# A change to a kernel

A Trainium2 kernel in Tile. Each change is traced through the code before it is run; then its result is given, and at the end why.

## The inputs

From the reference program:

~~~python
D_MODEL = 2048
BATCH = 1
SEQ = 256
DEPTH = 1
N_BRANCH = 4
BRANCH_W = D_MODEL // 4
FOX_HEADS = 8
FOX_HD = BRANCH_W // FOX_HEADS
Q_BLOCK = 128
CONV_W = BRANCH_W
CONV_K = 31
GLA_HEADS = 4
GLA_DK = BRANCH_W // 2
GLA_DV = BRANCH_W
GLA_HK = GLA_DK // GLA_HEADS
GLA_HV = GLA_DV // GLA_HEADS
GLA_RANK = 16
GLA_TEMP = 16.0
GLA_CHUNK = 16
POOL_GROUPS = 4
POOL_GW = BRANCH_W // POOL_GROUPS
POOL_WINDOWS = (2, 4, 8, 16)
D_FF = 5632
FFN_K = 3
EPS = 1e-6
IN_SIZES = (BRANCH_W, BRANCH_W, BRANCH_W, FOX_HEADS,
            2 * CONV_W,
            GLA_DK, GLA_DK, GLA_DV, GLA_RANK, GLA_DV,
            BRANCH_W,
            N_BRANCH * D_MODEL)
D_IN = sum(IN_SIZES)
kernel_name = "hybrid_fox_conformer_gla_pool_block"
_first_inputs = setup_inputs
_narrow_inputs = setup_inputs
~~~

The reference program's inputs, by name, type and shape:

~~~text
x: float32 [1, 256, 2048]
norm1_g: float32 [1, 2048]
w_in: float32 [1, 2048, 12824]
fox_fb: float32 [1, 8]
fox_qg: float32 [1, 64]
fox_kg: float32 [1, 64]
conv_dw: float32 [1, 31, 512]
conv_db: float32 [1, 512]
conv_ln_g: float32 [1, 512]
conv_ln_b: float32 [1, 512]
gla_wa: float32 [1, 16, 256]
gla_ba: float32 [1, 256]
gla_og: float32 [1, 512]
pool_w: float32 [1, 4, 128, 128]
pool_scale: float32 [1, 512]
gate_b: float32 [1, 8192]
w_branch: float32 [1, 4, 512, 2048]
w_out: float32 [1, 2048, 2048]
norm2_g: float32 [1, 2048]
ffn_up: float32 [1, 2048, 11264]
ffn_dw: float32 [1, 3, 11264]
ffn_db: float32 [1, 11264]
ffn_down: float32 [1, 5632, 2048]
~~~

## The kernel

This version passes the check below.

~~~python
from contextlib import ExitStack
import numpy as np
import concourse.bass as bass
import concourse.tile as tile
from concourse import mybir
from concourse._compat import with_exitstack
F32 = mybir.dt.float32
F32R = mybir.dt.float32r
U8 = mybir.dt.uint8
AF = mybir.ActivationFunctionType
ALU = mybir.AluOpType
AX = mybir.AxisListType
PSUM = bass.MemoryType.PSUM
P = 128
S = 256
NT = 2
D = 2048
KT = D // P
BW = 512
NB = 4
DFF = 5632
NPAIR = DFF // BW
FH, FD = 8, 64
GH = 4
CK = 31
EPS = 1e-6
C_FOX, W_FOX = 0, 1544
C_CZ = 1544
C_GQ, C_GK = 2568, 2824
C_GV, W_GLA = 3080, 1040
C_PZ = 4120
C_GT = 4632
LEVELS = (64, 32, 16, 8, 4, 2, 1)
NEG = -1e30
LOAD = 4 * BW
WR = 3
DOWN = (3, 3, 2, 3)
WINDOWS = (2, 4, 8, 16)
K_ID = 0
K_T = 128
K_TLO = K_T + 7 * 128
K_TUP = K_TLO + 128
K_M = K_TUP + 128
K_CB = K_M + 7 * 128
K_RC = K_CB + 256
K_SEL = K_RC + 64
K_MS = K_SEL + 1024
K_ALL = K_MS + 2
def shape_constants():
    c = np.zeros((P, K_ALL), np.float32)
    u = np.arange(P)[:, None]
    t = np.arange(P)[None, :]
    c[:, K_ID : K_ID + P] = u == t
    for i, h in enumerate(LEVELS):
        same = u // h == t // h
        up = (t // h) % 2 == 1
        c[:, K_T + i * P : K_T + (i + 1) * P] = same & np.where(up, u <= t, u > t)
        c[:, K_M + i * P : K_M + (i + 1) * P] = (u // (2 * h) == t // (2 * h)) & ((u // h) % 2 == 0) & up
    c[:, K_TLO : K_TLO + P] = u > t
    c[:, K_TUP : K_TUP + P] = u <= t
    c[:, K_CB + P : K_CB + 2 * P] = np.where(t <= u, 0.0, NEG)
    for g, w in enumerate(WINDOWS):
        c[:, K_RC + 16 * g : K_RC + 16 * (g + 1)] = 1.0 / np.minimum(np.arange(16) + 1, w)
    for h in range(FH):
        for r in (h, FH + h):
            r += 64 * (h % 2)
            c[r, K_SEL + h * P : K_SEL + (h + 1) * P] = 1.0
    for b in (0, 64):
        c[b : b + 8, K_MS + 1] = 1.0
        c[b + 8 : b + 16, K_MS] = 1.0
        c[b + 8 : b + 16, K_MS + 1] = -1.0
    return c
@with_exitstack
def layer(ctx, tc, a):
    nc = tc.nc
    V, A, T = nc.vector, nc.scalar, nc.tensor
    w_in = a["w_in"][0]
    w_out = a["w_out"][0]
    w_branch = a["w_branch"][0]
    ffn_up = a["ffn_up"][0]
    ffn_down = a["ffn_down"][0]
    cst = ctx.enter_context(tc.tile_pool(name="cst", bufs=1))
    wp = ctx.enter_context(tc.tile_pool(name="wp", bufs=3))
    ap_ = ctx.enter_context(tc.tile_pool(name="act", bufs=4))
    accp = ctx.enter_context(tc.tile_pool(name="accp", bufs=4, space=PSUM))
    tpp = ctx.enter_context(tc.tile_pool(name="tpp", bufs=2, space=PSUM))
    mxp = ctx.enter_context(tc.tile_pool(name="mxp", bufs=2, space=PSUM))
    ident = cst.tile([P, P], F32, name="ident")
    A.dma_start(out=ident, in_=a["consts"][:, K_ID : K_ID + P])
    ones = cst.tile([P, P], F32, name="ones")
    V.memset(ones, 1.0)
    vecT = cst.tile([P, 5, P], F32, name="vecT")
    bg = []
    credit = [0.0]
    def pump(ns):
        credit[0] += ns
        while bg and credit[0] > 0:
            try:
                credit[0] -= next(bg[0])
            except StopIteration:
                bg.pop(0)
        if not bg:
            credit[0] = 0.0
    later = []
    def step(ns):
        if later:
            later.pop(0)()
        else:
            pump(ns)
    def flush():
        while later:
            later.pop(0)()
    def drain():
        while bg:
            for _ in bg[0]:
                pass
            bg.pop(0)
        credit[0] = 0.0
    def wtile(name, dt, ks, n, size, bufs=None):
        w = wp.tile([P, size], dt, name=name, bufs=bufs)
        return w[:, : ks * n].rearrange("p (j n) -> p j n", j=ks)
    def units(src, c0, n, nk, ks, ahead):
        for k0 in range(0, nk, ks):
            if k0 % ahead == 0:
                m = min(ahead, nk - k0)
                raw = wtile("wr", F32, m, n, LOAD, WR)
                nc.sync.dma_start(
                    out=raw,
                    in_=src[k0 * P : (k0 + m) * P, c0 : c0 + n].rearrange("(j p) n -> p j n", p=P),
                )
            part = raw[:, k0 % ahead : k0 % ahead + ks]
            hi = wtile("wh", F32R, ks, n, 2 * BW)
            A.copy(out=hi, in_=part)
            lo = wtile("wl", F32R, ks, n, 2 * BW)
            V.tensor_tensor(out=lo, in0=part, in1=hi.bitcast(F32), op=ALU.subtract)
            yield k0, hi, lo
    def prod_tok(src, c0, n, stat, budget=1200.0, tail=False):
        nk = len(stat)
        acc = [accp.tile([P, 512], F32, name="acc") for _ in range(NT)]
        for k0, hi, lo in units(src, c0, n, nk, 2, LOAD // 512):
            for ts in ((0,), (1,)) if tail and k0 + 2 == nk else ((0, 1),):
                for j in range(2):
                    xh, xl = stat[k0 + j]
                    for t in ts:
                        s = slice(t * P, (t + 1) * P)
                        o = acc[t][:, :n]
                        T.matmul(o, xh[:, s], hi[:, j], start=(k0 + j == 0), stop=False)
                        T.matmul(o, xl[:, s], hi[:, j], start=False, stop=False)
                for j in range(2):
                    xh, _ = stat[k0 + j]
                    for t in ts:
                        s = slice(t * P, (t + 1) * P)
                        T.matmul(
                            acc[t][:, :n], xh[:, s], lo[:, j], start=False, stop=(k0 + j == nk - 1)
                        )
            step(budget)
        return acc
    def prod_feat(src, c0, stat, budget=1200.0, ahead=None):
        nk = len(stat)
        acc = [accp.tile([P, 512], F32, name="acc") for _ in range(2)]
        for k0, hi, lo in units(src, c0, 256, nk, 4, ahead or LOAD // 256):
            for j in range(4):
                xh, xl = stat[k0 + j]
                for f in range(2):
                    fs = slice(f * P, (f + 1) * P)
                    o = acc[f][:, :S]
                    T.matmul(o, hi[:, j, fs], xh, start=(k0 + j == 0), stop=False)
                    T.matmul(o, hi[:, j, fs], xl, start=False, stop=False)
            for j in range(4):
                xh, _ = stat[k0 + j]
                for f in range(2):
                    fs = slice(f * P, (f + 1) * P)
                    T.matmul(acc[f][:, :S], lo[:, j, fs], xh, start=False, stop=(k0 + j == nk - 1))
            step(budget)
        return [x[:, :S] for x in acc]
    def rsqrt(pool, ssq, n, scale, tag):
        v = pool.tile([P, n], F32, name=tag + "v", tag=tag + "v")
        V.tensor_scalar(v, ssq, scale, EPS, ALU.mult, ALU.add)
        r = pool.tile([P, n], F32, name=tag + "r", tag=tag + "r")
        A.activation(r, v, AF.Sqrt)
        V.reciprocal(out=r, in_=r)
        e = pool.tile([P, n], F32, name=tag + "e", tag=tag + "e")
        V.tensor_tensor(out=e, in0=v, in1=r, op=ALU.mult)
        V.tensor_tensor(out=e, in0=e, in1=r, op=ALU.mult)
        V.tensor_scalar(e, e, -0.5, 1.5, ALU.mult, ALU.add)
        V.tensor_tensor(out=r, in0=r, in1=e, op=ALU.mult)
        return r
    def split_out(hi, lo, src, scale=None):
        if scale is None:
            A.copy(out=hi, in_=src)
            V.tensor_tensor(out=lo, in0=src, in1=hi.bitcast(F32), op=ALU.subtract)
        else:
            A.activation(hi, src, AF.Identity, scale=scale)
            V.scalar_tensor_tensor(
                out=lo, in0=src, scalar=scale, in1=hi.bitcast(F32), op0=ALU.mult, op1=ALU.subtract
            )
    def act_tiles():
        return (
            ap_.tile([P, 4, S], F32R, name="ah", tag="ah"),
            ap_.tile([P, 4, S], F32R, name="al", tag="al"),
        )
    def transposed(get, scales=None, tiles=None):
        hi, lo = tiles or act_tiles()
        for b in range(2):
            pt = tpp.tile([P, 2, S], F32, name="pt")
            for i in range(2):
                for t in range(NT):
                    T.transpose(pt[:, i, t * P : (t + 1) * P], get(t, 2 * b + i), ident)
            if scales is None:
                split_out(hi[:, 2 * b : 2 * b + 2], lo[:, 2 * b : 2 * b + 2], pt)
            else:
                for i in range(2):
                    split_out(hi[:, 2 * b + i], lo[:, 2 * b + i], pt[:, i], scales[2 * b + i])
        return hi, lo
    def stationary(pairs):
        return [(hi[:, j], lo[:, j]) for hi, lo in pairs for j in range(4)]
    VEC = {}
    with ExitStack() as ph1:
        p1 = ph1.enter_context(tc.tile_pool(name="p1", bufs=1))
        gp = ph1.enter_context(tc.tile_pool(name="gp", bufs=5))
        op_ = ph1.enter_context(tc.tile_pool(name="op", bufs=2))
        rstd = cst.tile([P, NT], F32, name="rstd")
        rbc = cst.tile([P, S], F32, name="rbc")
        y = p1.tile([P, NT, D], F32, name="y")
        xin = a["x"][0].rearrange("(t p) d -> p t d", p=P)
        n1row = p1.tile([16, P], F32, name="n1row")
        A.dma_start(out=n1row, in_=a["norm1_g"][0].rearrange("(r c) -> r c", c=P))
        n1g = p1.tile([P, 16], F32, name="n1g")
        ssq = p1.tile([P, NT, 4], F32, name="ssq")
        hT = [act_tiles() for _ in range(4)]
        hS = stationary(hT)
        def make_h(q):
            qs = slice(q * BW, (q + 1) * BW)
            nc.sync.dma_start(out=y[:, :, qs], in_=xin[:, :, qs])
            if q == 0:
                pv = mxp.tile([P, 512], F32, name="mx")
                T.transpose(pv[:, :16], n1row, ident[:16, :16])
                V.tensor_copy(out=n1g, in_=pv[:, :16])
            transposed(
                lambda t, i: y[:, t, (4 * q + i) * P : (4 * q + i + 1) * P],
                [n1g[:, 4 * q + i : 4 * q + i + 1] for i in range(4)],
                hT[q],
            )
            for t in range(NT):
                sq = gp.tile([P, NT, BW], F32, name="gt")
                A.activation(sq[:, 0], y[:, t, qs], AF.Square, accum_out=ssq[:, t, q : q + 1])
        def make_rstd():
            s1 = p1.tile([P, NT], F32, name="ssq1")
            V.tensor_reduce(out=s1, in_=ssq, axis=AX.X, op=ALU.add)
            V.tensor_copy(out=rstd, in_=rsqrt(p1, s1, NT, 1.0 / D, "x"))
            for t in range(NT):
                rb = p1.tile([P, P], F32, name="rb")
                V.tensor_scalar(rb, ones, rstd[:, t : t + 1], None, ALU.mult)
                pb = mxp.tile([P, 512], F32, name="mx")
                T.matmul(pb[:, :P], rb, ident, start=True, stop=True)
                V.tensor_copy(out=rbc[:, t * P : (t + 1) * P], in_=pb[:, :P])
        def load_vectors(pool):
            vrow = pool.tile([P, 5, P], F32, name="vrow")
            def rows(name, src, tl, r0, r1):
                A.dma_start(out=vrow[r0:r1, tl, :], in_=src)
                VEC[name] = (tl, r0)
            rows("n2", a["norm2_g"][0].rearrange("(r c) -> r c", c=P), 0, 0, 16)
            rows("ps", a["pool_scale"][0].rearrange("(r c) -> r c", c=P), 0, 16, 20)
            rows("og", a["gla_og"][0].rearrange("(r c) -> r c", c=P), 0, 20, 24)
            rows("lg", a["conv_ln_g"][0].rearrange("(r c) -> r c", c=P), 0, 24, 28)
            rows("lb", a["conv_ln_b"][0].rearrange("(r c) -> r c", c=P), 0, 28, 32)
            rows("cb", a["conv_db"][0].rearrange("(r c) -> r c", c=P), 0, 32, 36)
            for r0, nm in ((36, "fox_qg"), (37, "fox_kg")):
                for i in range(2):
                    A.dma_start(out=vrow[r0 : r0 + 1, 0, i * FD : (i + 1) * FD], in_=a[nm])
            VEC["qg"], VEC["kg"] = (0, 36), (0, 37)
            rows("cw", a["conv_dw"][0].rearrange("k (r c) -> (k r) c", c=P), 1, 0, 124)
            fdw = a["ffn_dw"][0].rearrange("k (r c) -> (k r) c", c=P)
            A.dma_start(out=vrow[:, 2, :], in_=fdw[0:128])
            A.dma_start(out=vrow[:, 3, :], in_=fdw[128:256])
            A.dma_start(out=vrow[0:8, 4, :], in_=fdw[256:264])
            VEC["fw"] = (2, 0)
            rows("fb", a["ffn_db"][0].rearrange("(r c) -> r c", c=P), 4, 8, 96)
            for tl, n in ((0, 38), (1, 124), (2, 128), (3, 128), (4, 96)):
                pv = mxp.tile([P, 512], F32, name="mx")
                T.transpose(pv[:, :n], vrow[:n, tl, :], ident[:n, :n])
                V.tensor_copy(out=vecT[:, tl, :n], in_=pv[:, :n])
        def vec(name, i=0):
            tl, r0 = VEC[name]
            q = tl * P + r0 + i
            return vecT[:, q // P, q % P : q % P + 1]
        def o_tiles():
            return (
                op_.tile([P, 4, S], F32R, name="oh", tag="oh"),
                op_.tile([P, 4, S], F32R, name="ol", tag="ol"),
            )
        def z_tok(dst, c0, w, n):
            for b0 in range(0, w, n):
                m = min(n, w - b0)
                acc = prod_tok(w_in, c0 + b0, m, hS)
                for t in range(NT):
                    A.activation(
                        dst[:, t, b0 : b0 + m], acc[t][:, :m], AF.Identity, scale=rstd[:, t : t + 1]
                    )
        def z_feat(dst, c0, scale=None, ahead=None):
            acc = prod_feat(w_in, c0, hS, ahead=ahead)
            for f in range(2):
                if scale is None:
                    V.tensor_tensor(out=dst[f], in0=acc[f], in1=rbc, op=ALU.mult)
                else:
                    V.scalar_tensor_tensor(
                        out=dst[f], in0=acc[f], scalar=scale, in1=rbc, op0=ALU.mult, op1=ALU.mult
                    )
        def gates(n):
            out = []
            for d in range(4):
                bias = gp.tile([P, BW], F32, name="gb", tag="gb", bufs=3)
                col = n * D + d * BW
                nc.sync.dma_start(
                    out=bias, in_=a["gate_b"][0:1, col : col + BW].partition_broadcast(P)
                )
                acc = prod_tok(w_in, C_GT + col, BW, hS)
                g = gp.tile([P, NT, BW], F32, name="gt")
                for t in range(NT):
                    V.scalar_tensor_tensor(
                        out=g[:, t], in0=acc[t], scalar=rstd[:, t : t + 1], in1=bias,
                        op0=ALU.mult, op1=ALU.add,
                    )
                A.activation(g, g, AF.Sigmoid)
                out.append(g)
            return out
        def branch(n, g, oT, first=False, done=None):
            st = stationary([oT])
            for d in range(4):
                acc = prod_tok(w_branch[n], d * BW, BW, st)
                for t in range(NT):
                    yd = y[:, t, d * BW : (d + 1) * BW]
                    if first:
                        V.tensor_tensor(out=yd, in0=acc[t], in1=g[d][:, t], op=ALU.mult)
                    else:
                        V.tensor_tensor(out=g[d][:, t], in0=acc[t], in1=g[d][:, t], op=ALU.mult)
                        V.tensor_tensor(out=yd, in0=yd, in1=g[d][:, t], op=ALU.add)
                if done is not None:
                    done(d)
        def bcast(ap, dim, n):
            ap = ap.unsqueeze(dim)
            shape = list(ap.shape)
            shape[dim] = n
            return ap.to_broadcast(shape)
        def pool_branch(pp, pw, sA, oT):
            s0, s1 = sA
            sm = pp.tile([P, 4, S], F32, name="pmix")
            for g in range(4):
                src, dst = (s0, s1)
                for i in range(g + 1):
                    sh = 1 << i
                    V.tensor_tensor(
                        out=dst[:, 16:], in0=src[:, g, 16:] if i == 0 else src[:, 16:],
                        in1=src[:, g, 16 - sh : 16 + S - sh] if i == 0 else src[:, 16 - sh : 16 + S - sh],
                        op=ALU.add,
                    )
                    src, dst = dst, (s1 if dst is not s1 else pool_tmp)
                    yield 340
                V.tensor_tensor(
                    out=sm[:, g, 0:16], in0=src[:, 16:32], in1=rc[:, 16 * g : 16 * g + 16], op=ALU.mult
                )
                V.tensor_tensor(
                    out=sm[:, g, 0:16], in0=sm[:, g, 0:16], in1=s0[:, g, 16:32], op=ALU.subtract
                )
                V.scalar_tensor_tensor(
                    out=sm[:, g, 16:], in0=src[:, 32:], scalar=1.0 / WINDOWS[g], in1=s0[:, g, 32:],
                    op0=ALU.mult, op1=ALU.subtract,
                )
                yield 600
            for g in range(4):
                pm = mxp.tile([P, 512], F32, name="mx")
                T.matmul(pm[:, :S], pw[:, g], sm[:, g], start=True, stop=True)
                split_out(oT[0][:, g], oT[1][:, g], pm[:, :S], vec("ps", g))
                yield 340
        def conv_branch(pp, up, gt, oT):
            A.activation(gt, gt, AF.Sigmoid)
            V.tensor_tensor(out=up[:, :, CK - 1 :], in0=up[:, :, CK - 1 :], in1=gt, op=ALU.mult)
            yield 1100
            acc = pp.tile([P, 4, S], F32, name="cacc")
            for j in range(CK):
                for c in range(4):
                    if j == 0:
                        V.tensor_scalar(
                            acc[:, c], up[:, c, 0:S], vec("cw", c), vec("cb", c), ALU.mult, ALU.add
                        )
                    else:
                        V.scalar_tensor_tensor(
                            out=acc[:, c], in0=up[:, c, j : j + S], scalar=vec("cw", 4 * j + c),
                            in1=acc[:, c], op0=ALU.mult, op1=ALU.add,
                        )
                    yield 340
            nrm = pp.tile([P, NT, BW], F32, name="cnrm")
            for t in range(NT):
                pt = mxp.tile([P, 512], F32, name="mx")
                for c in range(4):
                    T.transpose(pt[:, c * P : (c + 1) * P], acc[:, c, t * P : (t + 1) * P], ident)
                st = pp.tile([P, 6], F32, name="cst6", bufs=2)
                V.bn_stats(out=st, in_=pt)
                mv = pp.tile([P, 2], F32, name="cmv", bufs=2)
                V.bn_aggr(out=mv, in_=st)
                r = rsqrt(pp, mv[:, 1:2], 1, 1.0, f"cv{t}")
                V.tensor_scalar(nrm[:, t], pt, mv[:, 0:1], r, ALU.subtract, ALU.mult)
                yield 2000
            for b in range(2):
                pt = mxp.tile([P, 512], F32, name="mx")
                ov = pp.tile([P, 2, S], F32, name="cov", bufs=2)
                for i in range(2):
                    c = 2 * b + i
                    for t in range(NT):
                        T.transpose(
                            pt[:, i * S + t * P : i * S + (t + 1) * P],
                            nrm[:, t, c * P : (c + 1) * P], ident,
                        )
                    A.activation(
                        ov[:, i], pt[:, i * S : (i + 1) * S], AF.Silu, bias=vec("lb", c), scale=vec("lg", c)
                    )
                split_out(oT[0][:, 2 * b : 2 * b + 2], oT[1][:, 2 * b : 2 * b + 2], ov)
                yield 700
        def logsig(pp, src, n, tag):
            e = pp.tile([P, n], F32, name=tag + "e")
            A.activation(e, src, AF.Abs)
            A.activation(e, e, AF.Exp, scale=-1.0)
            A.activation(e, e, AF.Ln, bias=1.0)
            return e
        def gla_branch(pp, zc, gqT, gkT, tms, msk, wab, oT):
            aug = pp.tile([32, S], F32, name="aug")
            V.memset(aug, 1.0)
            pa = mxp.tile([P, 512], F32, name="mx")
            for t in range(NT):
                T.transpose(pa[:16, t * P : (t + 1) * P], zc[:, t, 512:528], ident)
            V.tensor_copy(out=aug[0:16], in_=pa[:16, :S])
            lh = pp.tile([P, NT, 256], F32R, name="lh")
            ll = pp.tile([P, NT, 256], F32R, name="ll")
            pl = mxp.tile([P, 512], F32, name="mx")
            for t in range(NT):
                T.matmul(
                    pl[:, t * 256 : (t + 1) * 256], aug[0:17, t * P : (t + 1) * P], wab[0:17],
                    start=True, stop=True,
                )
            e = logsig(pp, pl, 512, "gl")
            la = pp.tile([P, 512], F32, name="la")
            V.tensor_scalar(la, pl, 0.0, 1.0 / 16.0, ALU.min, ALU.mult)
            V.scalar_tensor_tensor(
                out=la, in0=e, scalar=-1.0 / 16.0, in1=la, op0=ALU.mult, op1=ALU.add
            )
            split_out(lh.rearrange("p t d -> p (t d)"), ll.rearrange("p t d -> p (t d)"), la)
            yield 2500
            sr = pp.tile([P, NT, BW], F32, name="sr")
            A.activation(sr, zc[:, :, 528:1040], AF.Sigmoid)
            V.tensor_tensor(out=sr, in0=sr, in1=zc[:, :, 528:1040], op=ALU.mult)
            yield 1100
            go = pp.tile([P, NT, BW], F32, name="go")
            gss = pp.tile([P, NT * GH], F32, name="gss")
            X = pp.tile([P, 2, NT, 8, P], F32, name="gx")
            for dt in range(2):
                ds = slice(dt * P, (dt + 1) * P)
                for t in range(NT):
                    for b in range(2):
                        px = mxp.tile([P, 512], F32, name="mx")
                        if b == 0:
                            parts = ((px, tms[:, 0:512]),)
                        else:
                            parts = (
                                (px[:, 0:384], tms[:, 512:896]),
                                (px[:, 384:512], tms[:, 896 + t * P : 896 + (t + 1) * P]),
                            )
                        for o, m in parts:
                            T.matmul(o, lh[:, t, ds], m, start=True, stop=False)
                            T.matmul(o, ll[:, t, ds], m, start=False, stop=True)
                        A.activation(
                            X[:, dt, t, 4 * b : 4 * b + 4].rearrange("p l s -> p (l s)"), px, AF.Exp
                        )
                yield 300
            for li, h in enumerate(LEVELS):
                xv = X[:, :, :, li].rearrange("p d t (b u h) -> p (d t) b u h", u=2, h=h)
                for u_, src in ((1, gqT), (0, gkT)):
                    sv = src.rearrange("p d (t b u h) -> p (d t) b u h", t=NT, u=2, h=h)
                    V.tensor_tensor(
                        out=xv[:, :, :, u_], in0=xv[:, :, :, u_], in1=sv[:, :, :, u_], op=ALU.mult
                    )
                yield 700
            for t, src in ((0, gkT), (1, gqT)):
                V.tensor_tensor(
                    out=X[:, :, t, 7], in0=X[:, :, t, 7], in1=src[:, :, t * P : (t + 1) * P], op=ALU.mult
                )
            yield 700
            at = pp.tile([P, 2, 4, P], F32, name="at")
            ao = pp.tile([P, 2, 2, P], F32, name="ao")
            for li in (7, 0, 1, 2, 3, 4, 5, 6):
                for h in range(2):
                    hs = slice(h * 64, (h + 1) * 64)
                    ps = mxp.tile([P, 512], F32, name="mx")
                    for dt in range(2):
                        for t in range(NT):
                            q = 2 * dt + t
                            if li == 7:
                                l_, r_ = (x[hs, dt, t * P : (t + 1) * P] for x in (gkT, gqT))
                            else:
                                l_ = r_ = X[hs, dt, t, li]
                            T.matmul(ps[:, q * P : (q + 1) * P], l_, r_, start=True, stop=True)
                    pv_ = ps.rearrange("p (q s) -> p q s", q=4)
                    if li == 7:
                        V.tensor_tensor(out=at[:, h], in0=pv_, in1=bcast(ident, 1, 4), op=ALU.mult)
                    else:
                        V.copy_predicated(at[:, h], bcast(msk[:, li * P : (li + 1) * P], 1, 4), pv_)
                    yield 620
            for h in range(2):
                hs = slice(h * 64, (h + 1) * 64)
                ps = mxp.tile([P, 512], F32, name="mx")
                for dt in range(2):
                    T.matmul(
                        ps[:, dt * P : (dt + 1) * P], X[hs, dt, 0, 7], X[hs, dt, 1, 7], start=True, stop=True
                    )
                A.copy(out=ao[:, h], in_=ps[:, :256].rearrange("p (d s) -> p d s", d=2))
            for dt in range(2):
                po = mxp.tile([P, 512], F32, name="mx")
                for t in range(NT):
                    for h in range(2):
                        c = (2 * dt + h) * P
                        o = po[:, (2 * t + h) * P : (2 * t + h + 1) * P]
                        if t == 1:
                            T.matmul(o, ao[:, h, dt], zc[:, 0, c : c + P], start=True, stop=False)
                        T.matmul(o, at[:, h, 2 * dt + t], zc[:, t, c : c + P], start=(t == 0), stop=True)
                for t in range(NT):
                    for h in range(2):
                        q = GH * t + 2 * dt + h
                        A.activation(
                            go[:, t, (2 * dt + h) * P : (2 * dt + h + 1) * P],
                            po[:, (2 * t + h) * P : (2 * t + h + 1) * P],
                            AF.Square, accum_out=gss[:, q : q + 1],
                        )
                A.copy(
                    out=go[:, :, dt * 256 : (dt + 1) * 256], in_=po.rearrange("p (t c) -> p t c", t=NT)
                )
                yield 100
            r = rsqrt(pp, gss, NT * GH, 1.0 / P, "gr")
            for t in range(NT):
                gv = go[:, t].rearrange("p (h d) -> p h d", h=GH)
                V.tensor_tensor(
                    out=gv, in0=gv, in1=bcast(r[:, t * GH : (t + 1) * GH], 2, P), op=ALU.mult
                )
            V.tensor_tensor(out=go, in0=go, in1=sr, op=ALU.mult)
            yield 3000
            yield from o_transposed(go, oT, [vec("og", c) for c in range(4)])
        def o_transposed(src, oT, scales=None):
            for b in range(2):
                pt = mxp.tile([P, 512], F32, name="mx")
                for i in range(2):
                    for t in range(NT):
                        c = 2 * b + i
                        T.transpose(
                            pt[:, i * S + t * P : i * S + (t + 1) * P],
                            src[:, t, c * P : (c + 1) * P], ident,
                        )
                if scales is None:
                    split_out(
                        oT[0][:, 2 * b : 2 * b + 2], oT[1][:, 2 * b : 2 * b + 2],
                        pt.rearrange("p (i s) -> p i s", i=2),
                    )
                else:
                    for i in range(2):
                        c = 2 * b + i
                        split_out(oT[0][:, c], oT[1][:, c], pt[:, i * S : (i + 1) * S], scales[c])
                yield 700
        def fox_branch(pp, za, fb, sel, cb, msel, oT):
            rq = pp.tile([P, NT * 16], F32, name="fss")
            for t in range(NT):
                sq = pp.tile([P, 1024], F32, name="fsq")
                A.activation(sq, za[:, t, 0:1024], AF.Square)
                V.tensor_reduce(
                    out=rq[:, t * 16 : (t + 1) * 16], in_=sq.rearrange("p (h d) -> p h d", d=FD),
                    axis=AX.X, op=ALU.add,
                )
                yield 1200
            r = rsqrt(pp, rq, NT * 16, 1.0 / FD, "fr")
            for t in range(NT):
                zv = za[:, t, 0:1024].rearrange("p (h d) -> p h d", d=FD)
                V.tensor_tensor(
                    out=zv, in0=zv, in1=bcast(r[:, t * 16 : (t + 1) * 16], 2, FD), op=ALU.mult
                )
                yield 1200
            qs = pp.tile([P, 1], F32, name="fqs")
            V.tensor_scalar(qs, vec("qg"), vec("kg"), FD**-0.5, ALU.mult, ALU.mult)
            qkT = pp.tile([P, 4, 2, S], F32, name="fqk")
            for pr in range(4):
                pt = mxp.tile([P, 512], F32, name="mx")
                for i in range(2):
                    for t in range(NT):
                        T.transpose(
                            pt[:, i * S + t * P : i * S + (t + 1) * P],
                            za[:, t, i * 512 + pr * P : i * 512 + (pr + 1) * P], ident,
                        )
                A.activation(qkT[:, pr, 0], pt[:, 0:S], AF.Identity, scale=qs)
                V.tensor_copy(out=qkT[:, pr, 1], in_=pt[:, S : 2 * S])
                yield 340
            lf = pp.tile([P, NT, 8], F32, name="flf")
            for t in range(NT):
                V.tensor_tensor(out=lf[:, t], in0=za[:, t, 1536:1544], in1=fb, op=ALU.add)
            lff = lf.rearrange("p t h -> p (t h)")
            e = logsig(pp, lff, 16, "fl")
            V.tensor_scalar(lff, lff, 0.0, None, ALU.min)
            V.tensor_tensor(out=lff, in0=lff, in1=e, op=ALU.subtract)
            nlf = pp.tile([P, NT, P], F32, name="fnl")
            V.memset(nlf, 0.0)
            for i in (0, 8, 64, 72):
                V.tensor_scalar(nlf[:, :, i : i + 8], lf, -1.0, None, ALU.mult)
            yield 900
            pc = mxp.tile([P, 512], F32, name="mx")
            for t in range(NT):
                o = pc[:, 8 * t : 8 * t + 8]
                if t:
                    T.matmul(o, ones, lf[:, 0], start=True, stop=False)
                T.matmul(o, tri, lf[:, t], start=(t == 0), stop=True)
            ct = pp.tile([P, NT * 8], F32, name="fct")
            V.tensor_copy(out=ct, in_=pc[:, 0:16])
            pn = mxp.tile([P, 512], F32, name="mx")
            for t in range(NT):
                o = pn[:, t * P : (t + 1) * P]
                if t:
                    T.matmul(o, nlf[:, 0], ones, start=True, stop=False)
                T.matmul(o, nlf[:, t], tri, start=(t == 0), stop=True)
            ch = pp.tile([P, S], F32R, name="fch")
            V.tensor_copy(out=ch, in_=pn[:, :S])
            cm = pp.tile([P, S], F32, name="fcm")
            V.tensor_scalar(cm, ch.bitcast(F32), msel[:, 1:2], None, ALU.mult)
            cr = pp.tile([P, S], F32R, name="fcr")
            V.scalar_tensor_tensor(
                out=cr, in0=pn[:, :S], scalar=msel[:, 0:1], in1=cm, op0=ALU.mult, op1=ALU.add
            )
            yield 1200
            fo = pp.tile([P, NT, BW], F32, name="fo")
            for t in range(NT):
                w = P * (t + 1)
                for hf in range(2):
                    sc = pp.tile([P, 4, S], F32, name="fsc", bufs=2)
                    nh = 4 // (t + 1)
                    for h2 in range(t + 1):
                        ps = mxp.tile([P, 512], F32, name="mx")
                        for i in range(nh):
                            hl = h2 * nh + i
                            h = 2 * hl + hf
                            hs = slice(hf * 64, hf * 64 + 64)
                            o = ps[:, i * w : (i + 1) * w]
                            T.matmul(
                                o, qkT[hs, h // 2, 0, t * P : (t + 1) * P], qkT[hs, h // 2, 1, 0:w],
                                start=True, stop=False,
                            )
                            T.matmul(o, sel[hs, h], cr[hs, 0:w], start=False, stop=True)
                            V.scalar_tensor_tensor(
                                out=sc[:, hl, :w], in0=o, scalar=ct[:, 8 * t + h : 8 * t + h + 1],
                                in1=cb[:, S - w :], op0=ALU.add, op1=ALU.add,
                            )
                        yield 900
                    mx = pp.tile([P, 4], F32, name="fmx", bufs=2)
                    V.tensor_reduce(out=mx, in_=sc[:, :, :w], axis=AX.X, op=ALU.max)
                    V.tensor_scalar(mx, mx, -1.0, None, ALU.mult)
                    sm = pp.tile([P, 4], F32, name="fsm", bufs=2)
                    for hl in range(4):
                        A.activation(
                            sc[:, hl, :w], sc[:, hl, :w], AF.Exp, bias=mx[:, hl : hl + 1],
                            accum_out=sm[:, hl : hl + 1],
                        )
                    V.reciprocal(out=sm, in_=sm)
                    yield 700 * (t + 1)
                    pT = pp.tile([P, NT, 4, P], F32, name="fpT", bufs=2)
                    for s_ in range(t + 1):
                        pt = mxp.tile([P, 512], F32, name="mx")
                        for hl in range(4):
                            T.transpose(
                                pt[:, hl * P : (hl + 1) * P], sc[:, hl, s_ * P : (s_ + 1) * P], ident
                            )
                        A.copy(out=pT[:, s_].rearrange("p h t -> p (h t)"), in_=pt)
                    po = mxp.tile([P, 512], F32, name="mx")
                    for hl in range(4):
                        h = 2 * hl + hf
                        for s_ in range(t + 1):
                            T.matmul(
                                po[:, hl * FD : (hl + 1) * FD], pT[:, s_, hl],
                                za[:, s_, 1024 + h * FD : 1024 + (h + 1) * FD],
                                start=(s_ == 0), stop=(s_ == t),
                            )
                    V.tensor_tensor(
                        out=fo[:, t].rearrange("p (h u d) -> p h u d", u=2, d=FD)[:, :, hf],
                        in0=po[:, 0:256].rearrange("p (h d) -> p h d", d=FD),
                        in1=bcast(sm, 2, FD), op=ALU.mult,
                    )
                    yield 400
            yield from o_transposed(fo, oT)
        tri = cst.tile([P, P], F32, name="tri")
        A.dma_start(out=tri, in_=a["consts"][:, K_TUP : K_TUP + P])
        rc = cst.tile([P, 64], F32, name="rc")
        A.dma_start(out=rc, in_=a["consts"][:, K_RC : K_RC + 64])
        with tc.tile_pool(name="pDB", bufs=1) as pp:
            up = pp.tile([P, 4, CK - 1 + S], F32, name="up")
            V.memset(up[:, :, 0 : CK - 1], 0.0)
            gt = pp.tile([P, 4, S], F32, name="cgt")
            make_h(0)
            later += [lambda q=q: make_h(q) for q in range(1, 4)] + [make_rstd]
            later.append(lambda: load_vectors(pp))
            for b in range(2):
                z_feat(
                    [up[:, 2 * b + i, CK - 1 :] for i in range(2)], C_CZ + 256 * b, ahead=4 if b == 0 else None
                )
            for b in range(2):
                z_feat([gt[:, 2 * b + i] for i in range(2)], C_CZ + 512 + 256 * b)
            oB = o_tiles()
            bg.append(conv_branch(pp, up, gt, oB))
            pw = pp.tile([P, 4, P], F32, name="pw")
            A.dma_start(out=pw, in_=a["pool_w"][0].rearrange("g c d -> c g d"))
            s0 = pp.tile([P, 4, 16 + S], F32, name="s0")
            V.memset(s0[:, :, 0:16], 0.0)
            s1 = pp.tile([P, 16 + S], F32, name="s1")
            V.memset(s1[:, 0:16], 0.0)
            pool_tmp = pp.tile([P, 16 + S], F32, name="s2")
            V.memset(pool_tmp[:, 0:16], 0.0)
            for b in range(2):
                z_feat([s0[:, 2 * b + i, 16:] for i in range(2)], C_PZ + 256 * b)
            oD = o_tiles()
            bg.insert(0, pool_branch(pp, pw, (s0, s1), oD))
            g = gates(3)
            branch(3, g, oD, first=True)
            drain()
        with tc.tile_pool(name="pC", bufs=1) as pp:
            stg = pp.tile([P, 2, NT, 8, P], F32, name="gx").rearrange("p d t l s -> p (d t l s)")[:, : 16 * P]
            A.dma_start(out=stg, in_=a["consts"][:, K_T : K_T + 16 * P])
            tms = pp.tile([P, 9 * P], F32R, name="tms")
            A.copy(out=tms, in_=stg[:, : 9 * P])
            msk = pp.tile([P, 7 * P], U8, name="msk")
            A.copy(out=msk, in_=stg[:, 9 * P :])
            wab = pp.tile([32, 256], F32, name="wab")
            A.dma_start(out=wab[0:16], in_=a["gla_wa"][0])
            A.dma_start(out=wab[16:17], in_=a["gla_ba"])
            gqT = pp.tile([P, 2, S], F32, name="gqT")
            gkT = pp.tile([P, 2, S], F32, name="gkT")
            zc = pp.tile([P, NT, W_GLA], F32, name="zc")
            z_feat([gqT[:, i] for i in range(2)], C_GQ, scale=64**-0.5)
            z_feat([gkT[:, i] for i in range(2)], C_GK)
            z_tok(zc, C_GV, W_GLA, 348)
            oC = o_tiles()
            bg.append(gla_branch(pp, zc, gqT, gkT, tms, msk, wab, oC))
            g = gates(1)
            branch(1, g, oB)
            drain()
        with tc.tile_pool(name="pA", bufs=1) as pp:
            za = pp.tile([P, NT, W_FOX], F32, name="za")
            fb = pp.tile([P, 8], F32, name="fb")
            A.dma_start(out=fb, in_=a["fox_fb"].partition_broadcast(P))
            cb = pp.tile([P, S], F32, name="cb")
            A.dma_start(out=cb, in_=a["consts"][:, K_CB : K_CB + S])
            sst = pp.tile([P, 1024], F32, name="sst")
            A.dma_start(out=sst, in_=a["consts"][:, K_SEL : K_SEL + 1024])
            sel = pp.tile([P, 8, P], F32R, name="sel")
            A.copy(out=sel.rearrange("p h t -> p (h t)"), in_=sst)
            msel = pp.tile([P, 2], F32, name="msel")
            A.dma_start(out=msel, in_=a["consts"][:, K_MS : K_MS + 2])
            z_tok(za, C_FOX, W_FOX, 386)
            oA = o_tiles()
            bg.append(fox_branch(pp, za, fb, sel, cb, msel, oA))
            g = gates(2)
            branch(2, g, oC)
            g = gates(0)
            drain()
            yT = []
            branch(
                0, g, oA,
                done=lambda d: yT.append(
                    transposed(lambda t, i: y[:, t, (4 * d + i) * P : (4 * d + i + 1) * P])
                ),
            )
    p2 = ctx.enter_context(tc.tile_pool(name="p2", bufs=1))
    x2 = p2.tile([P, NT, D], F32, name="x2")
    nc.sync.dma_start(out=x2, in_=a["x"][0].rearrange("(t p) d -> p t d", p=P))
    yS = stationary(yT)
    hp = ctx.enter_context(tc.tile_pool(name="hp", bufs=4))
    h2S = []
    ss2 = p2.tile([P, NT, 4], F32, name="ss2")
    for d in range(4):
        acc = prod_tok(w_out, d * BW, BW, yS)
        for t in range(NT):
            xd = x2[:, t, d * BW : (d + 1) * BW]
            V.tensor_tensor(out=xd, in0=acc[t], in1=xd, op=ALU.add)
        hi = hp.tile([P, 4, S], F32R, name="h2h", tag="h2h")
        lo = hp.tile([P, 4, S], F32R, name="h2l", tag="h2l")
        for b in range(2):
            pt = tpp.tile([P, 2, S], F32, name="pt")
            for i in range(2):
                c = 4 * d + 2 * b + i
                for t in range(NT):
                    T.transpose(pt[:, i, t * P : (t + 1) * P], x2[:, t, c * P : (c + 1) * P], ident)
            for i in range(2):
                c = 4 * d + 2 * b + i
                split_out(hi[:, 2 * b + i], lo[:, 2 * b + i], pt[:, i], vec("n2", c))
        h2S += stationary([(hi, lo)])
        for t in range(NT):
            sq = p2.tile([P, BW], F32, name="sq2", bufs=2)
            A.activation(
                sq, x2[:, t, d * BW : (d + 1) * BW], AF.Square, accum_out=ss2[:, t, d : d + 1]
            )
    s2 = p2.tile([P, NT], F32, name="s2s")
    V.tensor_reduce(out=s2, in_=ss2, axis=AX.X, op=ALU.add)
    rstd2 = rsqrt(p2, s2, NT, 1.0 / D, "x2")
    up_ = ctx.enter_context(tc.tile_pool(name="fu", bufs=2))
    def half(pair, is_v, u):
        acc = prod_tok(ffn_up, (NPAIR if is_v else 0) * BW + pair * BW, BW, h2S)
        pu = up_.tile([P, NT, BW], F32, name="pu")
        for t in range(NT):
            A.activation(pu[:, t], acc[t], AF.Identity, scale=rstd2[:, t : t + 1])
        def conv(b):
            pt = tpp.tile([P, 2, S], F32, name="pt")
            for i in range(2):
                c = 2 * b + i
                for t in range(NT):
                    T.transpose(pt[:, i, t * P : (t + 1) * P], pu[:, t, c * P : (c + 1) * P], ident)
            for i in range(2):
                c = 2 * b + i
                ch = (NPAIR if is_v else 0) * 4 + pair * 4 + c
                A.activation(
                    u[:, c], pt[:, i], AF.Identity, bias=vec("fb", ch), scale=vec("fw", 2 * 88 + ch)
                )
                for sh, tap in ((1, 1), (2, 0)):
                    V.scalar_tensor_tensor(
                        out=u[:, c, sh:], in0=pt[:, i, : S - sh], scalar=vec("fw", tap * 88 + ch),
                        in1=u[:, c, sh:], op0=ALU.mult, op1=ALU.add,
                    )
                if not is_v:
                    A.activation(u[:, c], u[:, c], AF.Silu)
        later.extend([lambda: conv(0), lambda: conv(1)])
    def pair_up(pair):
        ua = up_.tile([P, 4, S], F32, name="ua")
        uv = up_.tile([P, 4, S], F32, name="uv")
        hi, lo = act_tiles()
        half(pair, False, ua)
        half(pair, True, uv)
        def glu():
            V.tensor_tensor(out=uv, in0=ua, in1=uv, op=ALU.mult)
            split_out(hi, lo, uv)
        later.append(glu)
        return hi, lo
    out = a["out"][0].rearrange("(t p) d -> p t d", p=P)
    def down(pairs, tiles, last):
        st = stationary(tiles)
        w = ffn_down[pairs[0] * BW : (pairs[-1] + 1) * BW]
        for d in range(4):
            ds = slice(d * BW, (d + 1) * BW)
            acc = prod_tok(w, d * BW, BW, st, tail=last and d == 3)
            for t in range(NT):
                V.tensor_tensor(out=x2[:, t, ds], in0=acc[t], in1=x2[:, t, ds], op=ALU.add)
                if last:
                    nc.sync.dma_start(out=out[:, t, ds], in_=x2[:, t, ds])
    pending = None
    p0 = 0
    for size in DOWN:
        pairs = list(range(p0, p0 + size))
        p0 += size
        tiles = []
        for i, pr in enumerate(pairs):
            tiles.append(pair_up(pr))
            if i == 0 and pending is not None:
                down(*pending, False)
        pending = (pairs, tiles)
    down(*pending, True)
_INS = [
    "x", "norm1_g", "w_in", "fox_fb", "fox_qg", "fox_kg", "conv_dw", "conv_db", "conv_ln_g", "conv_ln_b",
    "gla_wa", "gla_ba", "gla_og", "pool_w", "pool_scale", "gate_b", "w_branch", "w_out", "norm2_g",
    "ffn_up", "ffn_dw", "ffn_db", "ffn_down",
]
def kernel(**inputs):
    import concourse.bacc as bacc
    from concourse.bass_utils import run_bass_kernel_spmd
    nc = bacc.Bacc("TRN2", target_bir_lowering=False, num_devices=1)
    given = {n: np.ascontiguousarray(inputs[n]) for n in _INS}
    given["consts"] = shape_constants()
    arrays, args = {}, {}
    for n, v in given.items():
        arrays[f"in_{n}"] = v
        args[n] = nc.dram_tensor(f"in_{n}", v.shape, mybir.dt.from_np(v.dtype), kind="ExternalInput").ap()
    args["out"] = nc.dram_tensor("out", (1, S, D), F32, kind="ExternalOutput").ap()
    with tile.TileContext(nc) as tc:
        layer(tc, args)
    r = run_bass_kernel_spmd(nc, [arrays], core_ids=[0])
    return r.results[0]["out"]
~~~

## The check

Each version is built for the chip and then run in the instruction-level simulator with its race detector on. The run must end, and the outputs must be finite and agree with the reference within bounds. A version can fail by a data race, a semaphore race, a deadlock, NaN or inf, wrong values, a read of memory that it has not written, or a refusal by the build. The simulator fills memory that was never written with NaN and refuses most reads of bytes that still belong to an earlier tile. Tile gives a tile its slot at its first write; tiles of one tag take their slots in the order in which the code first writes them, while other ready work may be reordered; a deadlock over slots is found when the kernel is built.

## Change 1, to the kernel above

~~~diff
--- before.py
+++ after.py
@@ -104,12 +104,14 @@
     later = []
     def step(ns):
         if later:
-            later.pop(0)()
+            f = later.pop(0)
+            if f is not None:
+                f()
         else:
             pump(ns)
     def flush():
         while later:
-            later.pop(0)()
+            step(0)
     def drain():
         while bg:
             for _ in bg[0]:
@@ -119,25 +121,32 @@
     def wtile(name, dt, ks, n, size, bufs=None):
         w = wp.tile([P, size], dt, name=name, bufs=bufs)
         return w[:, : ks * n].rearrange("p (j n) -> p j n", j=ks)
-    def units(src, c0, n, nk, ks, ahead):
-        for k0 in range(0, nk, ks):
-            if k0 % ahead == 0:
-                m = min(ahead, nk - k0)
+    def units(src, c0, n, sizes, ahead):
+        k0 = have = 0
+        for i, ks in enumerate(sizes):
+            if k0 == have:
+                m = 0
+                for q in sizes[i:]:
+                    if m and m + q > ahead:
+                        break
+                    m += q
                 raw = wtile("wr", F32, m, n, LOAD, WR)
                 nc.sync.dma_start(
                     out=raw,
                     in_=src[k0 * P : (k0 + m) * P, c0 : c0 + n].rearrange("(j p) n -> p j n", p=P),
                 )
-            part = raw[:, k0 % ahead : k0 % ahead + ks]
+                base, have = k0, k0 + m
+            part = raw[:, k0 - base : k0 - base + ks]
             hi = wtile("wh", F32R, ks, n, 2 * BW)
             A.copy(out=hi, in_=part)
             lo = wtile("wl", F32R, ks, n, 2 * BW)
             V.tensor_tensor(out=lo, in0=part, in1=hi.bitcast(F32), op=ALU.subtract)
             yield k0, hi, lo
+            k0 += ks
     def prod_tok(src, c0, n, stat, budget=1200.0, tail=False):
         nk = len(stat)
         acc = [accp.tile([P, 512], F32, name="acc") for _ in range(NT)]
-        for k0, hi, lo in units(src, c0, n, nk, 2, LOAD // 512):
+        for k0, hi, lo in units(src, c0, n, [2] * (nk // 2), LOAD // 512):
             for ts in ((0,), (1,)) if tail and k0 + 2 == nk else ((0, 1),):
                 for j in range(2):
                     xh, xl = stat[k0 + j]
@@ -155,22 +164,22 @@
                         )
             step(budget)
         return acc
-    def prod_feat(src, c0, stat, budget=1200.0, ahead=None):
+    def prod_feat(src, c0, stat, acc=None, sizes=(4,) * 4, ahead=LOAD // 256, budget=1200.0):
         nk = len(stat)
-        acc = [accp.tile([P, 512], F32, name="acc") for _ in range(2)]
-        for k0, hi, lo in units(src, c0, 256, nk, 4, ahead or LOAD // 256):
-            for j in range(4):
+        acc = acc or [accp.tile([P, 512], F32, name="acc") for _ in range(2)]
+        for k0, hi, lo in units(src, c0, len(acc) * P, sizes, ahead):
+            nj = hi.shape[1]
+            for j in range(nj):
                 xh, xl = stat[k0 + j]
-                for f in range(2):
+                for f, o in enumerate(acc):
                     fs = slice(f * P, (f + 1) * P)
-                    o = acc[f][:, :S]
-                    T.matmul(o, hi[:, j, fs], xh, start=(k0 + j == 0), stop=False)
-                    T.matmul(o, hi[:, j, fs], xl, start=False, stop=False)
-            for j in range(4):
+                    T.matmul(o[:, :S], hi[:, j, fs], xh, start=(k0 + j == 0), stop=False)
+                    T.matmul(o[:, :S], hi[:, j, fs], xl, start=False, stop=False)
+            for j in range(nj):
                 xh, _ = stat[k0 + j]
-                for f in range(2):
+                for f, o in enumerate(acc):
                     fs = slice(f * P, (f + 1) * P)
-                    T.matmul(acc[f][:, :S], lo[:, j, fs], xh, start=False, stop=(k0 + j == nk - 1))
+                    T.matmul(o[:, :S], lo[:, j, fs], xh, start=False, stop=(k0 + j == nk - 1))
             step(budget)
         return [x[:, :S] for x in acc]
     def rsqrt(pool, ssq, n, scale, tag):
@@ -230,8 +239,8 @@
         hT = [act_tiles() for _ in range(4)]
         hS = stationary(hT)
         def make_h(q):
-            qs = slice(q * BW, (q + 1) * BW)
-            nc.sync.dma_start(out=y[:, :, qs], in_=xin[:, :, qs])
+            for qs in (slice(q * BW + i * 256, q * BW + (i + 1) * 256) for i in range(2)):
+                nc.sync.dma_start(out=y[:, :, qs], in_=xin[:, :, qs])
             if q == 0:
                 pv = mxp.tile([P, 512], F32, name="mx")
                 T.transpose(pv[:, :16], n1row, ident[:16, :16])
@@ -241,9 +250,12 @@
                 [n1g[:, 4 * q + i : 4 * q + i + 1] for i in range(4)],
                 hT[q],
             )
+        def make_ssq(q):
             for t in range(NT):
                 sq = gp.tile([P, NT, BW], F32, name="gt")
-                A.activation(sq[:, 0], y[:, t, qs], AF.Square, accum_out=ssq[:, t, q : q + 1])
+                A.activation(
+                    sq[:, 0], y[:, t, q * BW : (q + 1) * BW], AF.Square, accum_out=ssq[:, t, q : q + 1]
+                )
         def make_rstd():
             s1 = p1.tile([P, NT], F32, name="ssq1")
             V.tensor_reduce(out=s1, in_=ssq, axis=AX.X, op=ALU.add)
@@ -297,15 +309,16 @@
                     A.activation(
                         dst[:, t, b0 : b0 + m], acc[t][:, :m], AF.Identity, scale=rstd[:, t : t + 1]
                     )
-        def z_feat(dst, c0, scale=None, ahead=None):
-            acc = prod_feat(w_in, c0, hS, ahead=ahead)
-            for f in range(2):
+        def z_evac(dst, acc, scale=None):
+            for o, p in zip(dst, acc):
                 if scale is None:
-                    V.tensor_tensor(out=dst[f], in0=acc[f], in1=rbc, op=ALU.mult)
+                    V.tensor_tensor(out=o, in0=p, in1=rbc, op=ALU.mult)
                 else:
                     V.scalar_tensor_tensor(
-                        out=dst[f], in0=acc[f], scalar=scale, in1=rbc, op0=ALU.mult, op1=ALU.mult
-                    )
+                        out=o, in0=p, scalar=scale, in1=rbc, op0=ALU.mult, op1=ALU.mult
+                    )
+        def z_feat(dst, c0, scale=None):
+            z_evac(dst, prod_feat(w_in, c0, hS), scale)
         def gates(n):
             out = []
             for d in range(4):
@@ -695,12 +708,15 @@
             V.memset(up[:, :, 0 : CK - 1], 0.0)
             gt = pp.tile([P, 4, S], F32, name="cgt")
             make_h(0)
-            later += [lambda q=q: make_h(q) for q in range(1, 4)] + [make_rstd]
+            later += [lambda: make_h(1), None, lambda: make_h(2), None, lambda: make_h(3)]
+            acc = prod_feat(
+                w_in, C_CZ, hS, [p.tile([P, 512], F32, name=n) for p, n in ((accp, "acc"), (mxp, "mx")) for _ in range(2)],
+                sizes=(1, 1) + (2,) * 7, ahead=2,
+            )
+            flush()
+            later += [lambda q=q: make_ssq(q) for q in range(4)] + [make_rstd]
+            later.append(lambda: z_evac([up[:, c, CK - 1 :] for c in range(4)], acc))
             later.append(lambda: load_vectors(pp))
-            for b in range(2):
-                z_feat(
-                    [up[:, 2 * b + i, CK - 1 :] for i in range(2)], C_CZ + 256 * b, ahead=4 if b == 0 else None
-                )
             for b in range(2):
                 z_feat([gt[:, 2 * b + i] for i in range(2)], C_CZ + 512 + 256 * b)
             oB = o_tiles()
~~~

### Trace

1. The diff, hunk by hunk.
 - `step` tolerates `None`, and `flush` now calls `step(0)`.
 - `units` takes a `sizes` list and tracks `base`/`have`. It touches tags `wr`, `wh`, `wl`.
 - `prod_tok` passes `[2] * (nk // 2)`.
 - `prod_feat` accepts outside accumulators, `sizes` and `ahead`, with width `len(acc) * P`.
 - `make_h` splits its load into two DMAs, and the sum of squares moves to `make_ssq` (tag `gt`, tile `ssq`).
 - `z_feat` is split into `prod_feat` plus `z_evac`, which reads `rbc`.
 - The opening of `pDB` runs one 512-column product over two `acc` and two `mx` tiles. It then queues `make_ssq` x4, `make_rstd`, the evacuation and `load_vectors`.

2. `units`, first product: `sizes=(1, 1) + (2,) * 7`, `ahead=2`. At i=0, m goes 1, then 2, and the next 2 would make 4, so it breaks with m=2. The DMA loads k rows 0 and 1, giving base 0 and have 2. At i=1, k0=1 differs from have=2, so the slice is `raw[:, 1:2]`. At i=2, k0=2 equals have, m=2, base 2. The last unit has k0=14 and m=2, ending at 16. A raw tile uses 2*512=1024 of 2048 columns, and `wh` uses 2*512=1024 of 1024. This fits.

3. `units`, other callers. `prod_tok` with nk=16, 12, 8 or 4 gets m=4 each time, as before. Default `prod_feat` gets m=8 and 8*256=2048 columns, with `hi` at 4*256=1024. The slice `k0 - base` is 0 then 4. `k0 += ks` follows the yield, so the consumer sees the right k0. No index drifts.

4. Does the wide product read `hT` before it is written? `make_h(0)` runs first. Step 1 runs `make_h(1)`, step 2 is None, step 3 `make_h(2)`, step 4 None, step 5 `make_h(3)`. Unit 3 (k=4,5) follows step 3, and `hT[1]` was written at step 1. Unit 5 (k=8,9) uses `hT[2]`, written at step 3. Unit 7 (k=12,13) uses `hT[3]`, written at step 5. All writes precede their reads in code order.

5. Accumulators: four separate tiles of [P,512] F32, 2 KiB each, so one bank each. The Trainium skill's page on PSUM says a first matmul's clear covers the whole bank on the quadrants it writes, so these four groups, open at once and each with its own `start` on all 128 partitions, need different banks. Two slots of `accp` and two of `mxp` give that. `start` occurs only at k0+j==0 and `stop` at 15. The groups are sound.

6. `mx` slots before this: `make_h(0)` writes `pv`, read by `V.tensor_copy(out=n1g, in_=pv[:, :16])`, after which its slot can be released. The two `mx` accumulators then take both slots of `mxp` (`bufs=2`). `make_h(1)` to `make_h(3)` use only `tpp`, because the `pv` block is under `if q == 0`. The product itself can therefore finish.

7. Who frees those two `mx` slots? Their only reader is `later.append(lambda: z_evac([up[:, c, CK - 1 :] for c in range(4)], acc))`. The closure reads `acc` of `layer`, whose next assignment in that scope is in the `w_out` loop, long after; the binding is right. For c=2 and 3 the instruction is `V.tensor_tensor(out=o, in0=p, in1=rbc, op=ALU.mult)` with `p` in `mx`.

8. What writes `rbc`? `make_rstd`, queued ahead of that evacuation. For t=0 it does `pb = mxp.tile([P, 512], F32, name="mx")`, `T.matmul(pb[:, :P], rb, ident, ...)`, then `V.tensor_copy(out=rbc[:, 0:128], in_=pb[:, :P])`. Its first write to `pb` is the next `mx` write in code order after the two accumulators. With two slots both held, `pb` waits for one accumulator's release, and that needs the step 7 evacuation.

9. Could the evacuation be reordered ahead? It reads all of `rbc`, including columns written from `pb` for t=0 and t=1. So the evacuation waits on `rbc`, `rbc` waits on `pb`, `pb` waits on an `mx` slot, and the slot waits on the evacuation. Could another tile end this? `accp` slots belong to another pool, and `pv` was already consumed in granting the second accumulator its slot. No instruction outside the loop releases an `mx` slot. The cycle closes on every schedule.

10. Order of the queue against `z_feat`. After `flush()` the queue holds `make_ssq` 0..3, `make_rstd`, the evacuation, `load_vectors`. `z_feat` for gt b=0 has four units, so four steps, which consume exactly the four `make_ssq`. Its own `z_evac` then reads `rbc` while `make_rstd` has not been issued; that runs in the first step of b=1. In code order this is a read of `rbc` before any write, a second fault. Previously four steps covered `make_h` 1..3 and `make_rstd`, ahead of the first evacuation.

11. Remaining places. The split DMAs cover columns q*512 to q*512+511 completely. `make_ssq` reads `y` after those loads, and `branch(3, ..., first=True)` overwrites `y` later. `sq` of tag `gt` has five slots and is not held. Operands of `z_evac` are VectorE reads of one PSUM and one SBUF tensor, which the PSUM page allows.

12. Weighing. Two faults stand: the slot cycle over `mx` (steps 8 and 9), certain on every order, and the early read of `rbc` (step 10). Slot cycles are found when the kernel is built; a read of unwritten bytes would normally show in the simulated run. Some doubt remains over whether the early read is caught while tracing. The forecast is a deadlock over the two `mx` slots at build time.

Verdict before the run: it deadlocks (chance of passing: 2 in 100).

### Result

The version deadlocked.

~~~text
DeadlockException: Deadlock detected!
Tile rb_629 (needed by I-630, InstTensorScalarPtr from kernel.py::265) is waiting for a slot of tag 'rb' (without tag= or offset=, a tile's tag is its name) of pool 'p1' (bufs=1); all of that tag's slots are held by rb_624.
Tile gb_1572 (needed by I-1573, InstDMACopy from kernel.py::327) is waiting for a slot of tag 'gb' (without tag= or offset=, a tile's tag is its name) of pool 'gp' (bufs=3); all of that tag's slots are held by gb_1037, gb_1228, gb_1400.
Tile mx_626 (needed by I-627, InstMatmult from kernel.py::267) is waiting for a slot of tag 'mx' (without tag= or offset=, a tile's tag is its name) of pool 'mxp' (bufs=2); all of that tag's slots are held by mx_137, mx_138.
Tile acc_767 (needed by I-775, InstMatmult from kernel.py::176) is waiting for a slot of tag 'acc' (without tag= or offset=, a tile's tag is its name) of pool 'accp' (bufs=4); all of that tag's slots are held by acc_135, acc_136, acc_579, acc_580.
Tile wh_868 (needed by I-869, InstTensorCopy from kernel.py::141) is waiting for a slot of tag 'wh' (without tag= or offset=, a tile's tag is its name) of pool 'wp' (bufs=3); all of that tag's slots are held by wh_771, wh_803, wh_836.
Tile wr_1041 (needed by I-1042, InstDMACopy from kernel.py::134) is waiting for a slot of tag 'wr' (without tag= or offset=, a tile's tag is its name) of pool 'wp' (bufs=3); all of that tag's slots are held by wr_834, wr_903, wr_968.
If the tiles on a line above must be live at the same time, raise bufs= for their tag or give some of them another tag.
  line 894, in kernel: with tile.TileContext(nc) as tc:
~~~

## Trying a fix

Steps 7 to 9: `mx_626` is the `pb` of `make_rstd`, and `mx_137` and `mx_138` are the wide accumulators; `rb_629` waits behind it. The repair needs `pb` outside `mxp`; `tpp` is idle there. Step 10's early `rbc` read needs `make_rstd` within four steps.

~~~diff
--- before.py
+++ after.py
@@ -264,7 +264,7 @@
                 rb = p1.tile([P, P], F32, name="rb")
                 V.tensor_scalar(rb, ones, rstd[:, t : t + 1], None, ALU.mult)
-                pb = mxp.tile([P, 512], F32, name="mx")
-                T.matmul(pb[:, :P], rb, ident, start=True, stop=True)
-                V.tensor_copy(out=rbc[:, t * P : (t + 1) * P], in_=pb[:, :P])
+                pb = tpp.tile([P, 2, S], F32, name="pt")
+                T.matmul(pb[:, 0, :P], rb, ident, start=True, stop=True)
+                V.tensor_copy(out=rbc[:, t * P : (t + 1) * P], in_=pb[:, 0, :P])
         def load_vectors(pool):
             vrow = pool.tile([P, 5, P], F32, name="vrow")
@@ -715,5 +715,5 @@
             )
             flush()
-            later += [lambda q=q: make_ssq(q) for q in range(4)] + [make_rstd]
+            later += [lambda q=q: make_ssq(q) for q in range(3)] + [lambda: (make_ssq(3), make_rstd())]
             later.append(lambda: z_evac([up[:, c, CK - 1 :] for c in range(4)], acc))
             later.append(lambda: load_vectors(pp))
~~~

`rbc` now needs only `pt` slots, whose earlier holders are released by their own split reads, so the evacuation can free both `mx` slots before `load_vectors` wants one. The fourth step of the first `gt` product issues `make_rstd` before that product reads `rbc`. Its two `acc` slots then serve the second product. No PSUM bank is added. The remaining risk is a fault elsewhere in the reworked `units` that the build stop hid; a pass is expected. Chance of passing: 92 in 100.

The patched version passed the check.

The run confirms the two hunks together, not on a chip; neither was run alone, so the second is not proven needed. The patch cures the fault. It gives up separate steps for `make_ssq(3)` and `make_rstd`, and `pb` now shares slots with transposes. "needs only `pt` slots" is too narrow: `rb`, with `bufs=1`, and the `gt` slots are needed too. The `None` entries are another place for `make_ssq`.

## Why change 1 failed

The deciding rule, that a tag has only its `bufs` slots and a slot comes back after its tile's last use, is in the code and the message. In the passing kernel the same `pb` lines were safe because no open accumulator sat in `mxp`.

The second repair hunk goes by another rule: a reader must follow in code the write that it reads. Before the change, `make_h` 1 to 3 and `make_rstd` filled exactly the four steps ahead of the first evacuation.

On a chip. The build stops while the instructions are being ordered, so no program exists and nothing reaches a chip.

The trace in hindsight. The forecast was right, and steps 7 to 9 decided it. The result settles step 12's doubt about which fault is met first: the build reported the slot cycle and no early read. Step 10's early read of `rbc` was real by the code's order. The patched version does not have it, since `make_ssq(3)` and `make_rstd` share the fourth step, ahead of the first gate evacuation; the wide evacuation follows in the fifth. How the early read alone would be reported: not run.

To carry over. When a change parks long-lived accumulators in a pool shared with helpers, check whether work that their evacuation waits for needs a tile of that same tag while all its `bufs` slots are held. When entries are added to a queue drained one per step, recount the steps before the first reader of what the queue produces.
